# A change to a kernel

A Trainium2 kernel in raw Bass. Each change is traced through the code before it is run; then its result is given, and at the end why.

## The inputs

From the reference program:

~~~python
D_MODEL = 1024
BATCH = 1
SEQ = 256
DEPTH = 2
DEC_BATCH = 1
DEC_SEQ = 256
PAST_LEN = 128
GRID_W = 64
Q_BLOCK = 128
ROPE_THETA = 10000.0
EPS = 1e-6
N_HEADS_A = 8
N_KV_HEADS_A = 2
HEAD_DIM_A = 64
N_HEADS_B = 8
QK_NOPE_DIM = 64
QK_ROPE_DIM = 32
V_DIM_B = 64
Q_LORA = 256
KV_LORA = 128
WIDTH_A = N_HEADS_A * HEAD_DIM_A
WIDTH_B = N_HEADS_B * V_DIM_B
D_MIX = WIDTH_A + WIDTH_B
KV_WIDTH_A = N_KV_HEADS_A * HEAD_DIM_A
D_IN = WIDTH_A + 2 * KV_WIDTH_A + Q_LORA + KV_LORA + QK_ROPE_DIM
D_FF = 2816
CONV_W = 3
N_MOD = 6
kernel_name = "hybrid_gqa_mla_convffn_encoder"
_drawn_inputs = setup_inputs
def setup_inputs(seed: int = 0) -> dict:
    key = jax.random.key(seed)
    ks = jax.random.split(key, 24)
    f32 = jnp.float32
    def nrm(k, shape, scale):
        return jax.random.normal(k, shape, f32) * scale
    def gain(k, shape):
        return 1.0 + 0.02 * jax.random.normal(k, shape, f32)
    return {
        "x_prompt": nrm(ks[0], (BATCH, SEQ, D_MODEL), 1.0),
        "x_sample": nrm(ks[1], (DEC_BATCH, DEC_SEQ, D_MODEL), 1.0),
        "c_prompt": nrm(ks[2], (BATCH, D_MODEL), 1.0),
        "c_sample": nrm(ks[3], (DEC_BATCH, D_MODEL), 1.0),
        "w_ada": nrm(ks[4], (DEPTH, D_MODEL, N_MOD * D_MODEL), 0.02),
        "b_ada": nrm(ks[5], (DEPTH, N_MOD * D_MODEL), 0.01),
        "g_attn": gain(ks[6], (DEPTH, D_MODEL)),
        "w_in": nrm(ks[7], (DEPTH, D_MODEL, D_IN), D_MODEL ** -0.5),
        "g_q_a": gain(ks[8], (DEPTH, HEAD_DIM_A)),
        "g_k_a": gain(ks[9], (DEPTH, HEAD_DIM_A)),
        "g_cq": gain(ks[10], (DEPTH, Q_LORA)),
        "w_uq": nrm(ks[11], (DEPTH, Q_LORA, N_HEADS_B * (QK_NOPE_DIM + QK_ROPE_DIM)), Q_LORA ** -0.5),
        "g_ckv": gain(ks[12], (DEPTH, KV_LORA)),
        "w_ukv": nrm(ks[13], (DEPTH, KV_LORA, N_HEADS_B * (QK_NOPE_DIM + V_DIM_B)), KV_LORA ** -0.5),
        "g_out_a": gain(ks[14], (DEPTH, WIDTH_A)),
        "g_out_b": gain(ks[15], (DEPTH, WIDTH_B)),
        "w_o": nrm(ks[16], (DEPTH, D_MIX, D_MODEL), D_MIX ** -0.5),
        "g_ffn": gain(ks[17], (DEPTH, D_MODEL)),
        "w_up": nrm(ks[18], (DEPTH, D_MODEL, 2 * D_FF), D_MODEL ** -0.5),
        "conv_w": nrm(ks[19], (DEPTH, CONV_W, 2 * D_FF), CONV_W ** -0.5),
        "conv_b": nrm(ks[20], (DEPTH, 2 * D_FF), 0.01),
        "w_down": nrm(ks[21], (DEPTH, D_FF, D_MODEL), D_FF ** -0.5),
        "g_final": gain(ks[22], (D_MODEL,)),
    }
def setup_inputs(seed=0):
    import zlib
    import numpy as np
    out = dict(_drawn_inputs(seed))
    spreads = {}
    factors = {'g_attn': 8.0,
     'g_q_a': 8.0,
     'g_k_a': 8.0,
     'g_cq': 8.0,
     'g_ckv': 6.842,
     'g_out_a': 7.082,
     'g_out_b': 7.209,
     'g_ffn': 5.532,
     'conv_b': 8.0,
     'g_final': 2.821}
    for name, (base, spread) in spreads.items():
        noise = np.random.default_rng([zlib.crc32(name.encode()), seed]).standard_normal(out[name].shape)
        drawn = base * np.exp(spread * noise) if base else spread * noise
        out[name] = __import__('jax').numpy.asarray(drawn.astype(out[name].dtype))
    for name, factor in factors.items():
        out[name] = (out[name] * factor).astype(out[name].dtype)
    return out
~~~

## The kernel

This version passes the check below. Parts that the changes do not touch are left out, as marked.

~~~python
from contextlib import ExitStack
import concourse.bass as bass
import numpy as np
from concourse import mybir
F32 = mybir.dt.float32
F32R = mybir.dt.float32r
ALU = mybir.AluOpType
ACT = mybir.ActivationFunctionType
AX_X = mybir.AxisListType.X
P = 128
D_MODEL = 1024
DEPTH = 2
SEQ = 256
NSEQ = 2
T = NSEQ * SEQ
TT = T // P
KD = D_MODEL // P
# ... lines 18 to 20 left out
HEADS = 8
HD = 64
KV_HEADS = 2
NOPE = 64
ROT = 32
QK_B = NOPE + ROT
Q_LORA = 256
KV_LORA = 128
D_FF = 2816
FT = D_FF // P
N_MOD = 6
C_CQ = 0
C_CKV = C_CQ + Q_LORA
C_KR = C_CKV + KV_LORA
C_Q = C_KR + ROT
# ... lines 36 to 47 stand in the diff
S_UP, S_DOWN = [], []
_at = S_FFN
for _n in GROUPS:
    S_UP.append(_at)
    S_DOWN.append(_at + 2 * _n)
    _at += 2 * _n + KD
SLOTS = _at
# ... lines 55 to 57 left out
PC_GOUT = PC_GFFN + KD
PC_GCQ = PC_GOUT + KD
PC_GCKV = PC_GCQ + 2
PC_BADA = PC_GCKV + 1
PC_CW = PC_BADA + N_MOD * KD
PC_CB = PC_CW + 3 * 2 * FT
NPC = PC_CB + 2 * FT
SHIFT_A, SCALE_A, GATE_A, SHIFT_F, SCALE_F, GATE_F = range(N_MOD)
PAIRS = [("a", s, (p, p + 4)) for s in range(NSEQ) for p in range(4)]
PAIRS += [("b", s, (h, h + 1)) for s in range(NSEQ) for h in range(0, HEADS, 2)]
NP = len(PAIRS)
VW = HD + 1
S_BANK, PT_BANK, QT_BANK, O_BANK = (0, 2), 4, 6, 7
# ... lines 71 to 77 stand in the diff
ADA_RING = 4
HALVED = (4, 5, 6, 7, 8, 10)
# ... lines 80 to 88 stand in the diff
        plan += [(("up", g, i), S_UP[g] + 2 * i, n) for i, n in enumerate(ups[g])]
        plan += [(("down", g, m), S_DOWN[g] + m, n) for m, n in enumerate(downs[g])]
    plan = [((0,) + key, at, n) for key, at, n in plan]
    plan += [((1, "unit", i), SLOTS + S_WO - 1, 1) for i in range(1, KD + 1)]
# ... lines 93 to 96 left out
ADA_SLOT_AT = [0] * KD + [at for _, at, n in ADA_PLAN for _ in range(n)]
# ... lines 98 to 100 left out
def behind(k):
    at = ADA_SLOT_AT[k - ADA_RING]
# ... lines 103 to 112 left out
def plan_banks(L, count):
    use = {}
    def take(key, bank):
        use[key] = (bank, count[bank])
# ... lines 117 to 130 stand in the diff
    take("kat", 7)
    for k in range(KD):
        take(("ot", k), k % 4)
    for m in range(KD):
# ... lines 135 to 146 left out
def encoder_kernel(nc, x_t, c_t, c_rows, w_slots, shift_slots, ada_slots, params, g_qk, g_fin, tables, ident_d, y_t):
    ctx = ExitStack()
    with ctx:
# ... lines 150 to 152 left out
        def put(name, shape, dt=F32, at=None):
            size = 4 * int(np.prod(shape[1:]))
            if at is None:
                at = base[0]
                base[0] += (size + 31) // 32 * 32
            return nc.alloc_sbuf_tensor_at(name, shape, dt, offset=at)
        x = put("x", [P, KD, T])
        at_h = base[0]
        h_hi = put("h_hi", [P, KD, T], F32R)
        h_lo = put("h_lo", [P, KD, T], F32R)
# ... lines 163 to 166 left out
        w_hi = put("w_hi", [P, RING, SLOT], F32R)
        w_lo = put("w_lo", [P, RING, SLOT], F32R)
# ... lines 169 to 171 left out
        at_proj = base[0]
        proj = put("proj", [P, TT, D_IN])
        at_o = base[0]
# ... lines 175 to 180 left out
        par = put("par", [P, DEPTH, NPC])
# ... lines 182 to 184 left out
        ident = put("ident", [P, P])
        ones = put("ones", [P, P])
        eps = put("eps", [P, 1])
# ... lines 188 to 190 left out
        cg = put("cg", [P, 2, 2, HD])
        sg_t = put("sg_t", [P, 2, 2, HD])
        st_lat = put("st_lat", [P, 2, 8])
        st_qk = put("st_qk", [P, 2, 40])
# ... lines 195 to 197 left out
        va = put("va", [P, TT, KV_HEADS, VW])
        part = put("part", [P, 2, KD, NSEQ])
        unread = put("unread", [P, 6 * DEPTH])
        assert base[0] <= nc.sbuf_usable_end, base[0]
        qb = put("qb", [P, TT, HEADS, QK_B], at=at_h)
# ... lines 203 to 206 left out
        ct_hi = put("ct_hi", [P, 3, T], F32R, at=at_att)
        ct_lo = put("ct_lo", [P, 3, T], F32R, at=at_att + 6144)
# ... lines 209 to 211 left out
        ka_t = put("ka_t", [P, T], at=at_att + 24576)
        qb_tmp = put("qb_tmp", [P, TT, HEADS, ROT], at=at_att + 26624)
        junk_o = put("junk_o", [P, 512], at=at_cg)
        shift_row = put("shift_row", [NSEQ, SLOT], at=at_o)
# ... lines 216 to 224 stand in the diff
        ps = ctx.enter_context(nc.psum_tensor("ps", [P, 8, 512], F32))
        def qk_stat(r, h0, nh):
            return st_qk[:, r, :].rearrange("p (t h) -> p t h", t=TT)[:, :, h0:h0 + nh]
# ... lines 228 to 235 left out
        raw_landed = [sem(f"raw_landed{j}") for j in range(RING)]
# ... lines 237 to 245 left out
        full = [sem(f"bank_full{b}") for b in range(8)]
        free = [sem(f"bank_free{b}") for b in range(8)]
# ... lines 248 to 253 left out
        h_ready = sem("h_ready")
        sq_q = sem("sq_q")
        lat_sq = sem("lat_sq")
        lat_ready = sem("lat_ready")
        ct_hi_ready = sem("ct_hi_ready")
        ct_ready = sem("ct_ready")
        qk_sq = sem("qk_sq")
        qk_ms = sem("qk_ms")
        qk_root = sem("qk_root")
# ... lines 263 to 269 left out
        va_ready = sem("va_ready")
# ... lines 271 to 290 left out
        def bank(key):
            return USE[0][key][0]
        def n_use(L, key):
            return USE[L][key][1]
        def wait_full(eng, L, key, plus=0):
            eng.wait_ge(full[bank(key)], n_use(L, key) + 1 + plus)
        def wait_free(eng, L, key, plus=0):
            n = n_use(L, key) + plus
            if type(n) is not int or n > 0:
                eng.wait_ge(free[bank(key)], n)
# ... lines 301 to 305 left out
        def _(sp):
# ... lines 307 to 339 left out
        def _(pool):
# ... lines 341 to 360 left out
            for L in range(DEPTH):
# ... lines 362 to 379 left out
                pool.sem_inc(b_ready, 1)
                lo_slots(L * SLOTS + S_WO + 3, L * SLOTS + SLOTS)
        @block.tensor
        def _(pe):
            mm = nc.tensor.matmul
            pe.sem_inc(slot_free, RING - 1)
            def slot(L, s):
                pe.wait_ge(split_done, L * SLOTS + s + 1)
                return (L * SLOTS + s) % RING
            def product(out, stat, mov, first, last, release=0):
                hh = mm(out, stat[0], mov[0], start=first, stop=False)
                hl = mm(out, stat[0], mov[1], start=False, stop=False)
                if release >= 1:
                    hh.then_inc(slot_free, 1)
                if release >= 2:
                    hl.then_inc(slot_free, 1)
                return mm(out, stat[1], mov[0], start=False, stop=last)
# ... lines 397 to 399 left out
            def norm_sums(L, half):
# ... lines 401 to 405 left out
                if used > 0:
                    pe.wait_ge(free[6], used)
                for t in range(TT):
                    last = mm(ps[:, 6, t:t + 1], ssum[:, t * P:t * P + P], ones[:, 0:1], start=True, stop=True)
                last.then_inc(full[6], 1)
                pe.wait_ge(free[6], used + 1)
                pe.wait_ge(rstd_ready, n + 1)
                for t in range(TT):
                    last = mm(ps[:, 6, t * P:t * P + P], rstd[:, t:t + 1].broadcast_to([P, P]), ident[:], start=True, stop=True)
                last.then_inc(full[6], 1)
# ... lines 416 to 421 stand in the diff
                for t in range(TT):
                    last = nc.tensor.transpose(ps[:, k % 4, t * P:t * P + P], o_sb[:, t, k * P:k * P + P], ident[:])
                last.then_inc(full[k % 4], 1)
            def out_tile(L, m, ks, release):
                j = slot(L, S_WO + m)
                if 0 in ks:
                    wait_free(pe, L, ("wo", m))
# ... lines 429 to 432 left out
                if KD - 1 in ks:
                    last.then_inc(full[4 + m % 2], 1)
            def down_tile(L, g, m, ks, release):
# ... lines 436 to 445 left out
                if n - 1 in ks:
                    last.then_inc(full[bank(key)], 1)
            pe.wait_ge(const_ready, 1)
            pe.wait_ge(c_ready, 1)
            for k in range(KD):
                if k % 4 == 0:
                    pe.wait_ge(shift0_landed[k // 4], 16)
                for b in range(2):
                    last = mm(ps[0:NSEQ, b, :], cact[:, k, :], shift0[:, k, b * 512:(b + 1) * 512], start=(k == 0),
                              stop=(k == KD - 1))
                    if k == KD - 1:
                        last.then_inc(full[b], 1)
            pe.wait_ge(loaded, 16 * N_LOADS)
            pe.wait_ge(row_ready, 1)
            for j in range(KD):
                last = nc.tensor.transpose(ps[:, 7, 2 * j:2 * j + 2], shift_row[:, j * P:(j + 1) * P],
                                           ident[0:NSEQ, 0:NSEQ])
# ... lines 463 to 501 stand in the diff
                    if s == 0:
                        pe.wait_ge(ct_ready, 3 * L + 2)
# ... lines 504 to 513 stand in the diff
                    for t in range(TT):
                        key = ("ukv", s, t)
                        wait_free(pe, L, key)
                        product(ps[:, bank(key), :], [r[:, 2, t * P:t * P + P] for r in (ct_hi, ct_lo)],
                                [r[:, j, s * 512:s * 512 + 512] for r in (w_hi, w_lo)], True, True,
                                int(s == 0 and t == 0)).then_inc(full[bank(key)], 1)
                wait_free(pe, L, "kat")
                pe.wait_ge(qk_ready, len(QK_BLOCKS) * (L + 1))
                for t in range(TT):
                    last = nc.tensor.transpose(ps[:, 7, t * P:t * P + P], proj[:, t, C_K:C_K + P], ident[:])
                last.then_inc(full[7], 1)
                def fill(j, part):
# ... lines 526 to 531 stand in the diff
                        if group == "a":
                            last = nc.tensor.transpose(ps[:, QT_BANK, q * P:q * P + P],
                                                       proj[:, 2 * s + q, C_Q + heads[0] * P:C_Q + heads[0] * P + P],
                                                       ident[:])
# ... lines 536 to 539 left out
                                                       kb[:, 2 * s + q, heads[part], :], ident[:])
                    last.then_inc(qt_full, 1)
                def scores(j):
                    group, s, heads = PAIRS[j]
# ... lines 544 to 553 stand in the diff
                        for q in range(2):
                            if group == "a":
                                st, mv = qk_t[:, j % 2, u, 0, q * P:q * P + P], ka_t[:, s * SEQ:(s + 1) * SEQ]
                            else:
                                st, mv = qk_t[0:QK_B, j % 2, u, 0, q * P:q * P + P], qk_t[0:QK_B, j % 2, u, 1, :]
                            last = mm(ps[:, S_BANK[j % 2] + u, q * SEQ:(q + 1) * SEQ], st, mv, start=True, stop=True)
                    last.then_inc(s_full, 1)
                def prob_transposes(j):
                    if j == 0:
                        for t in range(2, TT):
                            key = ("ukv", 1, t)
                            pe.wait_ge(free[bank(key)], n_use(L, key) + 1)
                    pe.wait_ge(pt_ready, NP * L + j)
                    for u in range(2):
                        for q in range(2):
                            pe.wait_ge(exp_ready, 4 * (NP * L + j) + 2 * u + q + 1)
                            for k in range(2):
                                last = nc.tensor.transpose(ps[:, PT_BANK + u, k * SEQ + q * P:k * SEQ + q * P + P],
                                                           prob[:, j % 2, 2 * u + q, k * P:k * P + P], ident[:])
                    last.then_inc(pt_full, 1)
# ... lines 574 to 580 stand in the diff
                        for q in range(2):
                            for k in range(2):
                                v = va[:, 2 * s + k, u, :] if group == "a" else vb[:, 2 * s + k, heads[u], :]
                                c = (2 * u + q) * VW
# ... lines 585 to 614 left out
                for g, n in enumerate(GROUPS):
                    peeled = 0
                    if g == 0:
                        peeled = 1
                        for k in range(KD):
                            pe.wait_ge(h_ready, 16 * L + 8 + k + 1)
# ... lines 621 to 659 left out
        def _(act):
            A = nc.scalar.activation
# ... lines 662 to 672 left out
            def make_h(L, half):
                sh, sc = (SHIFT_A, SCALE_A) if half == 0 else (SHIFT_F, SCALE_F)
                act.wait_ge(mod_ready, max(ADA_NUMBER[(L, sc)], ADA_NUMBER.get((L, sh), 0)) + 2)
                for k in range(KD):
                    n = 16 * L + 8 * half + k
                    act.wait_ge(xn_ready, n + 1)
                    if n >= 2:
                        act.wait_ge(h_ready, n - 1)
                    for s in range(NSEQ):
                        c = slice(s * SEQ, (s + 1) * SEQ)
                        A(hf[:, k % 2, c], xn[:, k % 2, c], ACT.Identity, bias=mod[:, L, sh, k, s:s + 1],
                          scale=mod[:, L, sc, k, s:s + 1])
                    nc.scalar.drain()
                    nc.scalar.copy(h_hi[:, k, :], hf[:, k % 2, :]).then_inc(h_hi_ready, 1)
            def square_x(k, n):
                A(sq_x[:, n % 2, :], x[:, k, :], ACT.Square).then_inc(sq_ready, 1)
            def hi_slot(j, n, landed):
                act.wait_ge(slot_free, n + 1)
                act.wait_ge(raw_landed[j], landed)
                nc.scalar.copy(w_hi[:, j, :], w_raw[:, j, :]).then_inc(hi_done, 1)
            def split_hi(L, s):
                n = L * SLOTS + s
                if n < DEPTH * SLOTS:
                    hi_slot(n % RING, n, 16 * (n // RING + 1))
            def stats(g, s):
                for t in (2 * s, 2 * s + 1):
                    A(junk_o[:], o_sb[:, t, 512 * g:512 * g + 512], ACT.Square, scale=512 ** -0.5,
                      accum_out=st_o[:, 0, 2 * t + g:2 * t + g + 1])
                    nc.scalar.drain()
            def group_root(g):
                A(st_o[:, 1, g::2], st_o[:, 0, g::2], ACT.Sqrt, bias=eps[:]).then_inc(o_root, 1)
            def output_hi(L, k):
                wait_full(act, L, ("ot", k))
                A(h_hi[:, k, :], ps[:, k % 4, :], ACT.Identity,
                  scale=par[:, L, PC_GOUT + k:PC_GOUT + k + 1]).then_inc(ot_hi_ready, 1)
            act.wait_ge(c_landed, 32)
            A(cact[:], cact[:], ACT.Silu).then_inc(c_ready, 1)
            A(c_all[:], c_all[:], ACT.Silu).then_inc(c_rows_ready, 1)
# ... lines 711 to 716 left out
            for b in range(2):
                act.wait_ge(full[b], 1)
                nc.scalar.copy(shift_row[:, b * 512:(b + 1) * 512], ps[0:NSEQ, b, :])
            nc.scalar.drain()
            act.sem_inc(row_ready, 1)
            for b in range(2):
                act.sem_inc(free[b], 1)
            for s in range(3):
                split_hi(0, s)
# ... lines 726 to 778 stand in the diff
                    for t in tiles:
                        key = ("ukv", s, t)
                        wait_full(act, L, key)
                        to = kb[:, t, :, 0:NOPE] if s == 0 else vb[:, t, :, 0:HD]
                        nc.scalar.copy(to, ps[:, bank(key), :].rearrange("p (h d) -> p h d", h=HEADS)
                                       ).then_inc(free[bank(key)], 1)
# ... lines 785 to 788 left out
                act.sem_inc(free[7], 1)
                act.sem_inc(ka_ready, 1)
                def take_fill(j, part):
                    act.wait_ge(qt_full, FILLS * L + fills_before(j) + part + 1)
# ... lines 793 to 800 left out
                    act.sem_inc(qt_ready, 1)
                for i in range(-1, NP + 1):
# ... lines 803 to 821 left out
                    if 0 <= i < NP:
                        act.wait_ge(max_ready, NP * L + i + 1)
                        for c in range(4):
                            A(prob[:, i % 2, c, :], ps[:, S_BANK[i % 2] + c // 2, (c % 2) * SEQ:(c % 2 + 1) * SEQ],
                              ACT.Exp, bias=nmx[:, i, c:c + 1]).then_inc(exp_ready, 1)
# ... lines 827 to 854 left out
                for g, n in enumerate(GROUPS):
                    first = sum(GROUPS[:g])
                    with act.Fori(0, n // 2) as it:
                        for e in range(2):
                            tile = L * FT + first + e
                            for half in range(2):
# ... lines 861 to 863 left out
                                A(u_sb[:, e, half, :], ps[:, bank(key), :], ACT.Identity,
                                  bias=par[:, L, bass.ds(ft + PC_CB, 1)],
                                  scale=par[:, L, bass.ds(ft + (PC_CW + 2 * FT), 1)]).then_inc(mid_tap, 1)
# ... lines 867 to 890 left out
        def _(dve):
            V = nc.vector
            taken = [KD]
            def ada_at(L, key):
                for _ in range(ADA_TAKES.get((L,) + key, 0)):
                    (ada_half_slot if taken[0] // KD in HALVED else ada_slot)(taken[0] // KD, taken[0] % KD)
                    taken[0] += 1
# ... lines 898 to 915 left out
            def ada_half_slot(n, q):
# ... lines 917 to 921 left out
                for t in range(2):
                    for s in range(NSEQ):
                        V.scalar_tensor_tensor(out=ada_prod[:, 512 * s:512 * s + 512],
                                               in0=ada_raw[:, q % 4, 512 * t:512 * t + 512], scalar=1.0,
                                               in1=ps[:, 6 + s, :], op0=ALU.mult, op1=ALU.mult,
                                               accum_out=part[:, half, 2 * (q % 4) + t, s:s + 1])
# ... lines 928 to 933 left out
            def finish(L, v, total):
                m = mod[:, L, v, :, :]
                bias = par[:, L, PC_BADA + v * KD:PC_BADA + (v + 1) * KD]
# ... lines 937 to 979 left out
            def output_lo(L, k):
# ... lines 981 to 985 left out
                dve.sem_inc(free[k % 4], 1)
                dve.sem_inc(ot_ready, 1)
            def add_square(n):
# ... lines 989 to 991 left out
                dve.sem_inc(sq_q, 1)
            def update_x(L, key, k, v, plus=0, done=True):
# ... lines 994 to 1003 left out
                dve.sem_inc(free[bank(key)], 1)
                if done:
                    dve.sem_inc(x_upd, 1)
            dve.sem_inc(ada_used, 4)
# ... lines 1008 to 1014 left out
            dve.sem_inc(ssum_ready, 1)
            dve.wait_ge(full[7], 1)
            finish(0, SHIFT_A, ps[:, 7, 0:2 * KD].rearrange("p (k s) -> p k s", s=2))
            dve.sem_inc(free[7], 1)
            for L in range(DEPTH):
# ... lines 1020 to 1022 left out
                for w in range(2):
                    g = gqk[:, L, w:w + 1, :]
                    V.tensor_tensor(cg[:, w], cos_a, g.broadcast_to([P, 2, HD]), ALU.mult)
                    for hf_ in range(2):
                        def quarter(ap, f):
                            return ap.rearrange("p e (s f d) -> p e s f d", s=2, f=2)[:, :, :, f, :]
                        V.tensor_tensor(quarter(sg_t[:, w], hf_), quarter(sin_a, hf_),
                                        quarter(g, 1 - hf_).broadcast_to([P, 2, 2, HD // 4]), ALU.mult)
                ada_at(L, ("in", 0))
                dve.wait_ge(lat_sq, L + 1)
# ... lines 1033 to 1044 stand in the diff
                                        rot_view(sin_b[:, e:e + 1, :], f).broadcast_to([P, 2, 2, ROT // 4]), ALU.mult)
                for e in range(2):
# ... lines 1047 to 1094 stand in the diff
                        dve.wait_ge(s_full, NP * L + i + 1)
                        V.tensor_reduce(out=nmx[:, i, :], in_=ps[:, b:b + 2, :].rearrange("p u (q k) -> p (u q) k", q=2),
                                        op=ALU.max, axis=AX_X, negate=True).then_inc(max_ready, 1)
                    if 0 <= i - 2 < NP:
# ... lines 1099 to 1105 left out
                        for u in range(2):
                            col = heads[u] * HD + (512 if group == "b" else 0)
# ... lines 1108 to 1110 left out
                        dve.sem_inc(o_done, 1)
# ... lines 1112 to 1131 left out
                dve.sem_inc(ssum_ready, 1)
                normalise(L, 1)
                c_half[0] = None
                for g, n in enumerate(GROUPS):
                    first = sum(GROUPS[:g])
                    def tile(i, quad):
                        e = i % 2
                        at = 4 * quad + (first + i)
# ... lines 1140 to 1174 left out
                dve.sem_inc(ssum_ready, 1)
            assert taken[0] == N_ADA, taken
            root_inverse(2 * DEPTH)
            dve.wait_ge(full[6], USES[6] + 2)
            for k in range(KD):
                V.scalar_tensor_tensor(out=x[:, k, :], in0=x[:, k, :], scalar=gfin[:, k:k + 1], in1=ps[:, 6, :],
                                       op0=ALU.mult, op1=ALU.mult).then_inc(y_done, 1)
# ... lines 1182 to 1196 left out
def _pack(inp):
# ... lines 1198 to 1211 left out
    slots = np.zeros((DEPTH, SLOTS, P, SLOT), np.float32)
    w_in = f["w_in"]
    wa, kva = HEADS * HD, KV_HEADS * HD
    order = []
    base_cq = wa + 2 * kva
    order += list(range(base_cq, base_cq + Q_LORA + KV_LORA + ROT))
    for p in range(4):
        for g in range(2):
# ... lines 1220 to 1228 stand in the diff
    v = f["w_ukv"].reshape(DEPTH, P, HEADS, 2, HD).transpose(0, 1, 3, 2, 4)
    slots[:, S_UKV] = v.reshape(DEPTH, P, SLOT)
    def by_column_tile(w, k):
        n = w.shape[2] // P
# ... lines 1233 to 1235 left out
    first = 0
# ... lines 1237 to 1243 left out
    par = [_columns(f["g_attn"], KD), _columns(f["g_ffn"], KD),
# ... lines 1245 to 1266 left out
~~~

## The check

Each version is built for the chip and then run in the instruction-level simulator with its race detector on. The run must end, and the outputs must be finite and agree with the reference within bounds. A version can fail by a data race, a semaphore race, a deadlock, NaN or inf, wrong values, a read of memory that it has not written, or a refusal by the build. The simulator fills memory that was never written with NaN and refuses most reads of bytes that still belong to an earlier tile.

## Change 1, to the kernel above

~~~diff
--- before.py
+++ after.py
@@ -36,12 +36,14 @@
 C_K = C_Q + HEADS * HD
 C_V = C_K + KV_HEADS * HD
 D_IN = C_V + KV_HEADS * HD
-CHUNKS = [(C_CQ, 256), (C_CKV, 160), (C_Q, 256), (C_Q + 256, 256), (C_K, 256)]
+CHUNKS = [(C_CQ, Q_LORA + KV_LORA + ROT, 2), (C_Q, HEADS * HD, 2), (C_K, 2 * KV_HEADS * HD, 4)]
+S_CHUNK = [0, KD // 2, KD]
+LAT_BANK = (2, 3, 2)
 SLOT = 1024
 RING = 4
 GROUPS = [8, 8, 6]
 S_IN = 0
-S_UQ = S_IN + 2 * len(CHUNKS)
+S_UQ = S_IN + 10
 S_UKV = S_UQ + 2
 S_WO = S_UKV + 1
 S_FFN = S_WO + KD
@@ -71,7 +73,7 @@
 def fills_before(j):
     return sum(1 if PAIRS[i][0] == "a" else 2 for i in range(j))
 FILLS = fills_before(NP)
-QK_BLOCKS = [(0, 0, 4), (0, 4, 4), (1, 8, 2)]
+QK_BLOCKS = [(0, 0, 8), (1, 8, 2)]
 ORDER = [(0, SCALE_A), (0, GATE_A), (0, SHIFT_F), (0, SCALE_F), (0, GATE_F),
          (1, SHIFT_A), (1, SCALE_A), (1, GATE_A), (1, SCALE_F), (1, SHIFT_F), (1, GATE_F)]
 ADA_NUMBER = {v: n for n, v in enumerate(ORDER)}
@@ -80,9 +82,9 @@
 def ada_half(n, q):
     return (n + q // 4) % 2
 def ada_plan():
-    plan = [(("in", 0), 4, 1), (("in", 1), 8, 1), (("in", 2), 9, 1)]
+    plan = [(("in", 0), 2, 4)]
     plan += [(("unit", i), S_WO - 1, 1) for i in range(1, NP + 1)]
-    plan += [(("wo", m), S_WO + m, 1) for m in range(1, 6)]
+    plan += [(("wo", m), S_WO + m, 1) for m in range(1, 5)]
     ups = [[1] * 8, [1, 2, 1, 2, 1, 2, 1, 1], [2, 1, 1, 1, 1, 1]]
     downs = [[0, 1, 1, 1, 1, 1, 1, 1], [0, 1, 1, 1, 1, 1, 1, 1], [0] * 8]
     for g in range(len(GROUPS)):
@@ -117,14 +119,17 @@
         count[bank] += 1
     take("norm1", 6)
     take("rstd1", 6)
-    for c in range(len(CHUNKS)):
-        for t in range(TT):
-            take(("proj", c, t), t)
+    for t in range(TT):
+        take(("proj", 0, t), t)
+    for t in range(TT):
+        take(("proj", 1, t), 4 + t)
+    for b in range(2):
+        take(("kv", b), b)
     for j in range(3):
-        take(("lat", j), 4 + j)
+        take(("lat", j), LAT_BANK[j])
     for s in range(2):
         for t in range(TT):
-            take(("uq", s, t), t)
+            take(("uq", s, t), 4 + t)
     for s in range(2):
         for t in range(TT):
             take(("ukv", s, t), 4 + t % 2)
@@ -216,9 +221,10 @@
         xn = put("xn", [P, 2, T], at=at_o)
         hf = put("hf", [P, 2, T], at=at_o + 4096)
         sq_x = put("sq_x", [P, 2, T], at=at_o + 10240)
-        sq_qk = put("sq_qk", [P, TT, 4 * HD], at=at_o)
-        rope_tmp = put("rope_tmp", [P, TT, 4 * HD], at=at_o + 4096)
         junk = put("junk", [P, 512], at=at_o + 14336)
+        sq_qk = put("sq_qk", [P, TT, HEADS * HD], at=at_o)
+        rope_tmp = put("rope_tmp", [P, TT, HEADS * HD], at=at_o + 8192)
+        sq_k = put("sq_k", [P, TT, P], at=at_proj)
         u_sb = put("u_sb", [P, 2, 2, T], at=at_proj)
         sil = put("sil", [P, 2, T], at=at_proj + 8192)
         af = put("af", [P, 2, T], at=at_proj + 12288)
@@ -416,6 +422,11 @@
                 if next_key:
                     wait_free(pe, L, next_key)
                     keep_warm(bank(next_key), NORM_WARM)
+            def latent_transposes(L, i):
+                wait_free(pe, L, ("lat", i))
+                for t in range(TT):
+                    last = nc.tensor.transpose(ps[:, LAT_BANK[i], t * P:t * P + P], proj[:, t, i * P:i * P + P], ident[:])
+                last.then_inc(full[LAT_BANK[i]], 1)
             def output_transposes(L, k):
                 pe.wait_ge(o_ready, 2 * L + k // 4 + 1)
                 wait_free(pe, L, ("ot", k))
@@ -463,39 +474,40 @@
             last.then_inc(full[7], 1)
             for L in range(DEPTH):
                 norm_sums(L, 0)
-                for c, (col, width) in enumerate(CHUNKS):
-                    if c == len(CHUNKS) - 1:
+                def part(c, j, k, t, out, first, last, release=0):
+                    _, width, n = CHUNKS[c]
+                    w = [r[:, j, k % n * width:(k % n + 1) * width] for r in (w_hi, w_lo)]
+                    return product(out, [r[:, k, t * P:t * P + P] for r in (h_hi, h_lo)], w, first, last, release)
+                for c in range(2):
+                    for k in range(KD):
+                        if k % 2 == 0:
+                            j = slot(L, S_IN + S_CHUNK[c] + k // 2)
+                        if c == 0:
+                            pe.wait_ge(h_ready, 16 * L + k + 1)
+                        for t in range(TT):
+                            key = ("proj", c, t)
+                            if k == 0:
+                                wait_free(pe, L, key)
+                            last = part(c, j, k, t, ps[:, bank(key), 0:CHUNKS[c][1]], k == 0, k == KD - 1,
+                                        int(k % 2 == 0 and t == 0))
+                            if k == KD - 1:
+                                last.then_inc(full[bank(key)], 1)
+                for t in range(TT):
+                    if t % 2 == 0:
+                        wait_free(pe, L, ("kv", t // 2))
+                    for k in range(KD):
+                        if t == 0 and k % 4 == 0:
+                            slot(L, S_IN + S_CHUNK[2] + k // 4)
+                        j = (L * SLOTS + S_IN + S_CHUNK[2] + k // 4) % RING
+                        last = part(2, j, k, t, ps[:, t // 2, t % 2 * 256:t % 2 * 256 + 256], k == 0, k == KD - 1,
+                                    int(k == 0 and t == 0))
+                    if t % 2 == 1:
+                        last.then_inc(full[t // 2], 1)
+                    if t == 1:
                         pe.wait_ge(lat_ready, L + 1)
-                        for j in range(3):
-                            wait_free(pe, L, ("lat", j))
-                            for t in range(TT):
-                                last = nc.tensor.transpose(ps[:, 4 + j, t * P:t * P + P], proj[:, t, j * P:j * P + P], ident[:])
-                            last.then_inc(full[4 + j], 1)
-                    halves = [0, 0]
-                    def part(k, t, first, last, release=0):
-                        j = halves[k // 4]
-                        w = [r[:, j, (k % 4) * width:(k % 4 + 1) * width] for r in (w_hi, w_lo)]
-                        st = [r[:, k, t * P:t * P + P] for r in (h_hi, h_lo)]
-                        return product(ps[:, t, 0:width], st, w, first, last, release)
-                    if c == 0:
-                        for k in range(KD):
-                            if k % 4 == 0:
-                                halves[k // 4] = slot(L, S_IN + k // 4)
-                            pe.wait_ge(h_ready, 16 * L + k + 1)
-                            for t in range(TT):
-                                if k == 0:
-                                    wait_free(pe, L, ("proj", c, t))
-                                last = part(k, t, k == 0, k == KD - 1, int(k == 0 and t == 0))
-                                if k == KD - 1:
-                                    last.then_inc(full[t], 1)
-                    else:
-                        for t in range(TT):
-                            wait_free(pe, L, ("proj", c, t))
-                            for k in range(KD):
-                                if t == 0 and k % 4 == 0:
-                                    halves[k // 4] = slot(L, S_IN + 2 * c + k // 4)
-                                last = part(k, t, k == 0, k == KD - 1, 2 * int(k == 0 and t == 0))
-                            last.then_inc(full[t], 1)
+                        for i in range(2):
+                            latent_transposes(L, i)
+                latent_transposes(L, 2)
                 width = 4 * QK_B
                 for s in range(2):
                     j = slot(L, S_UQ + s)
@@ -504,10 +516,10 @@
                     for t in range(TT):
                         wait_free(pe, L, ("uq", s, t))
                         for k in range(2):
-                            last = product(ps[:, t, 0:width], [r[:, k, t * P:t * P + P] for r in (ct_hi, ct_lo)],
+                            last = product(ps[:, 4 + t, 0:width], [r[:, k, t * P:t * P + P] for r in (ct_hi, ct_lo)],
                                            [r[:, j, k * width:(k + 1) * width] for r in (w_hi, w_lo)], k == 0, k == 1,
                                            (1 + int(s == 0)) * int(k == 0 and t == 0))
-                        last.then_inc(full[t], 1)
+                        last.then_inc(full[4 + t], 1)
                 def expand_kv(s):
                     j = slot(L, S_UKV)
                     pe.wait_ge(ct_ready, 3 * L + 3)
@@ -526,6 +538,9 @@
                     group, s, heads = PAIRS[j]
                     n = FILLS * L + fills_before(j) + part
                     pe.wait_ge(qt_ready, n)
+                    if j == 0:
+                        key = ("uq", 1, QT_BANK - 4)
+                        pe.wait_ge(free[QT_BANK], n_use(L, key) + 1)
                     if group == "b" and j == NP // 2 and part == 0:
                         pe.wait_ge(b_ready, L + 1)
                     for q in range(2):
@@ -544,10 +559,11 @@
                     pe.wait_ge(qt_ready, FILLS * L + fills_before(j + 1))
                     if j == 0:
                         pe.wait_ge(ka_ready, L + 1)
-                    if j < 2:
-                        for t in range(S_BANK[j], S_BANK[j] + 2):
-                            key = ("uq", 1, t)
-                            pe.wait_ge(free[bank(key)], n_use(L, key) + 1)
+                    if j == 0:
+                        for b in range(2):
+                            pe.wait_ge(free[b], n_use(L, ("kv", b)) + 1)
+                    elif j == 1:
+                        pe.wait_ge(ct_ready, 3 * L + 3)
                     else:
                         pe.wait_ge(exp_ready, 4 * (NP * L + j - 1))
                     for u in range(2):
@@ -574,7 +590,7 @@
                 def outputs(j):
                     group, s, heads = PAIRS[j]
                     if j == 0:
-                        pe.wait_ge(va_ready, L + 1)
+                        pe.wait_ge(va_ready, 2 * L + 2)
                     pe.wait_ge(o_done, NP * L + j)
                     pe.wait_ge(pt_ready, NP * L + j + 1)
                     for u in range(2):
@@ -726,53 +742,49 @@
             for L in range(DEPTH):
                 root_of_norm(n_use(L, "norm1") + 1, 2 * L)
                 make_h(L, 0)
-                split_hi(L, 3)
-                for c, (col, width) in enumerate(CHUNKS):
-                    for t in range(TT):
-                        wait_full(act, L, ("proj", c, t))
-                        if col == C_K:
-                            nc.scalar.copy(proj[:, t, C_K:C_V], ps[:, t, 0:P])
-                            nc.scalar.copy(va[:, t, :, 0:HD], ps[:, t, P:2 * P].rearrange("p (g d) -> p g d", g=2))
-                            nc.scalar.drain()
-                            act.sem_inc(free[t], 1)
-                        else:
-                            nc.scalar.copy(proj[:, t, col:col + width], ps[:, t, 0:width]).then_inc(free[t], 1)
-                    if col == C_K:
-                        act.sem_inc(va_ready, 1)
-                    if c == 1:
-                        nc.scalar.drain()
-                        for t in range(TT):
-                            A(junk[:, 0:Q_LORA], proj[:, t, C_CQ:C_CQ + Q_LORA], ACT.Square, scale=Q_LORA ** -0.5,
-                              accum_out=st_lat[:, 0, t:t + 1])
-                            nc.scalar.drain()
-                            A(junk[:, 0:KV_LORA], proj[:, t, C_CKV:C_CKV + KV_LORA], ACT.Square,
-                              scale=KV_LORA ** -0.5, accum_out=st_lat[:, 0, 4 + t:5 + t])
-                            nc.scalar.drain()
-                        A(st_lat[:, 1, :], st_lat[:, 0, :], ACT.Sqrt, bias=eps[:]).then_inc(lat_sq, 1)
-                    if c >= 2:
-                        w, h0, nh = QK_BLOCKS[c - 2]
-                        n = len(QK_BLOCKS) * L + c - 2
-                        nc.scalar.drain()
-                        A(sq_qk[:, :, 0:nh * HD], proj[:, :, C_Q + h0 * HD:C_Q + (h0 + nh) * HD],
-                          ACT.Square).then_inc(qk_sq, 1)
-                        act.wait_ge(qk_ms, n + 1)
-                        A(qk_stat(1, h0, nh), qk_stat(0, h0, nh), ACT.Sqrt, bias=eps[:],
-                          scale=1.0 / HD).then_inc(qk_root, 1)
-                    if c == len(CHUNKS) - 2:
-                        for j in range(3):
-                            wait_full(act, L, ("lat", j))
-                            A(ct_hi[:, j, :], ps[:, 4 + j, :], ACT.Identity,
-                              scale=par[:, L, PC_GCQ + j:PC_GCQ + j + 1]).then_inc(ct_hi_ready, 1)
-                    if c < len(CHUNKS) - 1:
-                        for s in range(2):
-                            split_hi(L, 2 * c + 4 + s)
+                for s in range(3, 7):
+                    split_hi(L, s)
+                for t in range(TT):
+                    wait_full(act, L, ("proj", 0, t))
+                    A(junk[:, 0:Q_LORA], ps[:, t, 0:Q_LORA], ACT.Square, scale=Q_LORA ** -0.5,
+                      accum_out=st_lat[:, 0, t:t + 1])
+                    nc.scalar.drain()
+                    A(junk[:, 0:KV_LORA], ps[:, t, Q_LORA:Q_LORA + KV_LORA], ACT.Square, scale=KV_LORA ** -0.5,
+                      accum_out=st_lat[:, 0, 4 + t:5 + t])
+                    nc.scalar.drain()
+                A(st_lat[:, 1, :], st_lat[:, 0, :], ACT.Sqrt, bias=eps[:]).then_inc(lat_sq, 1)
+                for s in range(7, 11):
+                    split_hi(L, s)
+                def root_of_heads(b):
+                    _, h0, nh = QK_BLOCKS[b]
+                    act.wait_ge(qk_ms, len(QK_BLOCKS) * L + b + 1)
+                    A(qk_stat(1, h0, nh), qk_stat(0, h0, nh), ACT.Sqrt, bias=eps[:], scale=1.0 / HD).then_inc(qk_root, 1)
+                def latent_hi(i):
+                    wait_full(act, L, ("lat", i))
+                    A(ct_hi[:, i, :], ps[:, LAT_BANK[i], :], ACT.Identity,
+                      scale=par[:, L, PC_GCQ + i:PC_GCQ + i + 1]).then_inc(ct_hi_ready, 1)
+                for t in range(TT):
+                    wait_full(act, L, ("proj", 1, t))
+                    A(sq_qk[:, t, :], ps[:, 4 + t, :], ACT.Square).then_inc(qk_sq, 1)
+                split_hi(L, 11)
+                root_of_heads(0)
+                for i in range(2):
+                    latent_hi(i)
+                for b in range(2):
+                    wait_full(act, L, ("kv", b))
+                    kv2 = ps[:, b, :].rearrange("p (t c) -> p t c", t=2)
+                    A(sq_k[:, 2 * b:2 * b + 2, :], kv2[:, :, 0:P], ACT.Square).then_inc(qk_sq, 1)
+                    nc.scalar.copy(va[:, 2 * b:2 * b + 2, :, 0:HD],
+                                   kv2[:, :, P:2 * P].rearrange("p t (g d) -> p t g d", g=2)).then_inc(va_ready, 1)
+                latent_hi(2)
+                root_of_heads(1)
                 for s in range(2):
                     split_hi(L, S_UQ + 2 + s)
                 for s in range(2):
                     for t in range(TT):
                         wait_full(act, L, ("uq", s, t))
-                        A(qb[:, t, 4 * s:4 * s + 4, :], ps[:, t, 0:4 * QK_B].rearrange("p (h d) -> p h d", h=4),
-                          ACT.Identity, scale=QK_B ** -0.5).then_inc(free[t], 1)
+                        A(qb[:, t, 4 * s:4 * s + 4, :], ps[:, 4 + t, 0:4 * QK_B].rearrange("p (h d) -> p h d", h=4),
+                          ACT.Identity, scale=QK_B ** -0.5).then_inc(free[4 + t], 1)
                     if s == 0:
                         split_hi(L, S_UQ + 4)
                 def take_kv(s, tiles):
@@ -1033,12 +1045,12 @@
                 V.reciprocal(st_lat[:, 0, :], st_lat[:, 1, :])
                 V.drain()
                 for t in range(TT):
-                    V.tensor_scalar(proj[:, t, C_CQ:C_CKV], proj[:, t, C_CQ:C_CKV], st_lat[:, 0, t:t + 1], None, ALU.mult)
-                    V.tensor_scalar(proj[:, t, C_CKV:C_KR], proj[:, t, C_CKV:C_KR], st_lat[:, 0, 4 + t:5 + t], None,
+                    V.tensor_scalar(proj[:, t, C_CQ:C_CKV], ps[:, t, C_CQ:C_CKV], st_lat[:, 0, t:t + 1], None, ALU.mult)
+                    V.tensor_scalar(proj[:, t, C_CKV:C_KR], ps[:, t, C_CKV:C_KR], st_lat[:, 0, 4 + t:5 + t], None,
                                     ALU.mult)
                 V.drain()
                 dve.sem_inc(lat_ready, 1)
-                kr = proj[:, :, C_KR:C_KR + ROT]
+                kr = ps[:, 0:TT, C_KR:C_KR + ROT]
                 for e in range(2):
                     for f in range(2):
                         V.tensor_tensor(rot_view(kr_tmp[:, e::2, :], f), rot_view(kr[:, e::2, :], 1 - f),
@@ -1047,48 +1059,70 @@
                     V.tensor_tensor(kr_rot[:, e::2, :], kr[:, e::2, :], cos_b[:, e:e + 1, :].broadcast_to([P, 2, ROT]),
                                     ALU.mult)
                 V.drain()
+                for t in range(TT):
+                    dve.sem_inc(free[t], 1)
                 V.tensor_tensor(kr_rot[:], kr_rot[:], kr_tmp[:], ALU.add).then_inc(kr_ready, 1)
-                for n, (w, h0, nh) in enumerate(QK_BLOCKS, len(QK_BLOCKS) * L):
-                    dve.wait_ge(qk_sq, n + 1)
+                def latent_lo(i):
+                    dve.wait_ge(ct_hi_ready, 3 * L + i + 1)
+                    V.scalar_tensor_tensor(out=ct_lo[:, i, :], in0=ps[:, LAT_BANK[i], :],
+                                           scalar=par[:, L, PC_GCQ + i:PC_GCQ + i + 1],
+                                           in1=ct_hi[:, i, :].bitcast(F32), op0=ALU.mult, op1=ALU.subtract)
+                    V.drain()
+                    dve.sem_inc(free[LAT_BANK[i]], 1)
+                    dve.sem_inc(ct_ready, 1)
+                def head_tile(b, t):
+                    if b == 0:
+                        return ps[:, 4 + t, :]
+                    return ps[:, t // 2, t % 2 * 256:t % 2 * 256 + P]
+                def rotate(b):
+                    w, h0, nh = QK_BLOCKS[b]
+                    def view(ap, f):
+                        return ap.rearrange("p (h s f d) -> p h s f d", s=2, f=2, d=HD // 4)[:, :, :, f, :]
+                    for t in range(TT):
+                        for f in range(2):
+                            tb = sg_t[:, w, t % 2:t % 2 + 1, :].rearrange("p o (s f d) -> p o s f d", s=2, f=2)[:, :, :, f, :]
+                            V.tensor_tensor(view(rope_tmp[:, t, 0:nh * HD], f), view(head_tile(b, t), 1 - f),
+                                            tb.broadcast_to([P, nh, 2, HD // 4]), ALU.mult)
+                    V.drain()
+                    dve.wait_ge(qk_sq, 6 * L + (TT if b == 0 else TT + 2))
+                    for t in range(TT):
+                        xv = head_tile(b, t).rearrange("p (h d) -> p h d", d=HD)
+                        V.tensor_tensor(xv, xv, cg[:, w, t % 2:t % 2 + 1, :].broadcast_to([P, nh, HD]), ALU.mult)
                     V.tensor_reduce(out=qk_stat(0, h0, nh),
-                                    in_=sq_qk[:, :, 0:nh * HD].rearrange("p t (h d) -> p t h d", d=HD),
+                                    in_=(sq_qk if b == 0 else sq_k)[:].rearrange("p t (h d) -> p t h d", d=HD),
                                     op=ALU.add, axis=AX_X)
                     V.drain()
                     dve.sem_inc(qk_ms, 1)
-                    blk = proj[:, :, C_Q + h0 * HD:C_Q + (h0 + nh) * HD]
                     for t in range(TT):
-                        for f in range(2):
-                            def view(ap, f):
-                                return ap.rearrange("p (h s f d) -> p h s f d", s=2, f=2, d=HD // 4)[:, :, :, f, :]
-                            tb = sg_t[:, w, t % 2:t % 2 + 1, :].rearrange("p o (s f d) -> p o s f d", s=2, f=2)[:, :, :, f, :]
-                            V.tensor_tensor(view(rope_tmp[:, t, 0:nh * HD], f), view(blk[:, t, :], 1 - f),
-                                            tb.broadcast_to([P, nh, 2, HD // 4]), ALU.mult)
+                        V.tensor_tensor(head_tile(b, t), head_tile(b, t), rope_tmp[:, t, 0:nh * HD], ALU.add)
+                def scale_heads(b):
+                    w, h0, nh = QK_BLOCKS[b]
+                    dve.wait_ge(qk_root, len(QK_BLOCKS) * L + b + 1)
+                    V.reciprocal(qk_stat(0, h0, nh), qk_stat(1, h0, nh))
                     V.drain()
                     for t in range(TT):
-                        xv = blk[:, t, :].rearrange("p (h d) -> p h d", d=HD)
-                        V.tensor_tensor(xv, xv, cg[:, w, t % 2:t % 2 + 1, :].broadcast_to([P, nh, HD]), ALU.mult)
-                    V.drain()
-                    V.tensor_tensor(blk, blk, rope_tmp[:, :, 0:nh * HD], ALU.add)
-                    dve.wait_ge(qk_root, n + 1)
-                    V.reciprocal(qk_stat(0, h0, nh), qk_stat(1, h0, nh))
-                    V.drain()
-                    blk4 = blk.rearrange("p t (h d) -> p t h d", d=HD)
-                    V.tensor_tensor(blk4, blk4, st_qk[:, 0, :].rearrange("p (t h o) -> p t h o", t=TT, o=1)[
-                        :, :, h0:h0 + nh, :].broadcast_to([P, TT, nh, HD]), ALU.mult)
+                        V.tensor_tensor(proj[:, t, C_Q + h0 * HD:C_Q + (h0 + nh) * HD].rearrange("p (h d) -> p h d", d=HD),
+                                        head_tile(b, t).rearrange("p (h d) -> p h d", d=HD),
+                                        st_qk[:, 0, :].rearrange("p (t h o) -> p t h o", t=TT, o=1)[:, t, h0:h0 + nh, :]
+                                        .broadcast_to([P, nh, HD]), ALU.mult)
                     V.drain()
                     dve.sem_inc(qk_ready, 1)
-                    if n % len(QK_BLOCKS) == 0:
-                        ada_at(L, ("in", 1))
-                    if n % len(QK_BLOCKS) == 1:
-                        for j in range(3):
-                            dve.wait_ge(ct_hi_ready, 3 * L + j + 1)
-                            V.scalar_tensor_tensor(out=ct_lo[:, j, :], in0=ps[:, 4 + j, :],
-                                                   scalar=par[:, L, PC_GCQ + j:PC_GCQ + j + 1],
-                                                   in1=ct_hi[:, j, :].bitcast(F32), op0=ALU.mult, op1=ALU.subtract)
-                            V.drain()
-                            dve.sem_inc(free[4 + j], 1)
-                            dve.sem_inc(ct_ready, 1)
-                        ada_at(L, ("in", 2))
+                for t in range(TT):
+                    wait_full(dve, L, ("proj", 1, t))
+                rotate(0)
+                scale_heads(0)
+                for t in range(TT):
+                    dve.sem_inc(free[4 + t], 1)
+                for i in range(2):
+                    latent_lo(i)
+                for b in range(2):
+                    wait_full(dve, L, ("kv", b))
+                rotate(1)
+                latent_lo(2)
+                scale_heads(1)
+                dve.wait_ge(va_ready, 2 * L + 2)
+                for b in range(2):
+                    dve.sem_inc(free[b], 1)
                 for i in range(NP + 2):
                     if i < NP:
                         b = S_BANK[i % 2]
@@ -1220,9 +1254,10 @@
             order += list(range((p + 4 * g) * HD, (p + 4 * g + 1) * HD))
     order += list(range(wa, wa + 2 * kva))
     w_in = w_in[:, :, order]
-    for c, (col, width) in enumerate(CHUNKS):
-        v = w_in[:, :, col:col + width].reshape(DEPTH, 2, 4, P, width).transpose(0, 1, 3, 2, 4)
-        slots[:, S_IN + 2 * c:S_IN + 2 * c + 2, :, 0:4 * width] = v.reshape(DEPTH, 2, P, 4 * width)
+    for c, (col, width, n) in enumerate(CHUNKS):
+        v = w_in[:, :, col:col + width].reshape(DEPTH, KD // n, n, P, width).transpose(0, 1, 3, 2, 4)
+        at = S_IN + S_CHUNK[c]
+        slots[:, at:at + KD // n, :, 0:n * width] = v.reshape(DEPTH, KD // n, P, n * width)
     width = 4 * QK_B
     v = f["w_uq"].reshape(DEPTH, 2, P, 2, width).transpose(0, 3, 2, 1, 4)
     slots[:, S_UQ:S_UQ + 2, :, 0:2 * width] = v.reshape(DEPTH, 2, P, 2 * width)
~~~

### Trace

1. The hunks in order.
- `CHUNKS` becomes three (416, 512 and 256 wide); `S_CHUNK` and `LAT_BANK = (2, 3, 2)` are new, and `S_UQ` stays 10.
- `QK_BLOCKS` has two entries.
- `ada_plan` has four takes at ("in", 0) and four at "wo".
- `plan_banks`: proj 0 on banks 0-3, proj 1 on 4-7, kv on 0-1, lat on 2, 3, 2, uq on 4-7.
- `sq_qk` and `rope_tmp` grow to 8192 bytes each at `at_o`; `sq_k` is new at `at_proj`.
- PE: `latent_transposes`, new projection loops, uq on `4 + t`, and waits for j == 0, j == 1 and `va_ready`.
- ACT: squares come straight from PSUM; q and k are no longer copied to `proj`.
- DVE: latents, rope and scaling read PSUM; latents and scaling write `proj`.
- `_pack` uses the new slot layout.

2. Does the packing match the slots? Chunk 0 has n = 2, so 2·416 = 832 ≤ 1024 over four slots (0-3). Chunk 1 has 2·512 = 1024 over slots 4-7. Chunk 2 has 4·256 = 1024 over slots 8-9. PE indexes `k % n * width` in slot `S_CHUNK[c] + k // n`, which agrees with the reshape. Each output fits one bank: 416, 512, and two tiles of 256.

3. Do ring releases still add up? Before: 1 + 4·2 = 9 for ten slots. After: 4 + 4 + 1 = 9. A release at a slot's first product stands for the slot before it. The kv loop holds slots 8 and 9 for all t and releases once; uq s == 0 releases 2. ACT's `split_hi(L, 10)` needs 11 counts in layer 0: 3 initial plus 8 from slots 0-7, reached without further ACT work. `split_hi(L, 11)` needs the ninth, from kv t = 0, which needs only banks 0-1 freed by DVE after kr. No stall here.

4. Do the other counts agree? ADA takes: 4 + 4 replaces 3 + 5, the same total. `qk_sq` rises 4 + 2 = 6 per layer, and DVE waits for 6L + 4, then 6L + 6. `va_ready` rises 2 per layer, matching `2 * L + 2`. `qk_ms` and `qk_root` count two blocks. Bank 2 is used as proj 0, lat 0, lat 2, each with one full and one free; DVE frees it in the kr part and in `latent_lo`. The counts hold.

5. Could the engines wait in a circle? PE's lat 2 needs bank 2 freed by `latent_lo(0)`, which follows `scale_heads(0)`. That needs `qk_root`, which ACT gives after `qk_ms`. DVE's `rotate(1)` needs kv full, which PE gives before lat 2, and ACT's k squares, which come before ACT's `latent_hi(2)`. Then `latent_lo(2)` follows. The chain ends.

6. Overlays at `at_o`: `rope_tmp` spans bytes 8192-16383, over `sq_x` and `junk`. ACT wrote `junk` before the `lat_sq` increment, with drains, and DVE passed `dve.wait_ge(lat_sq, L + 1)` earlier. `sq_qk` covers `xn` and `hf`; ACT writes it after `wait_full` of proj 1, whose products come after PE's waits on all eight `h_ready` counts of the half. The lines that increment `h_ready` are left out; nothing printed points to a fault.

7. Overlay at `at_proj`: `sq_k = put("sq_k", [P, TT, P], at=at_proj)` takes 4·128·4 = 2048 bytes, i.e. elements 0-511 of each partition. `proj` is [P, 4, 1184] from the same offset, so `sq_k` is exactly `proj[:, 0, 0:512]`. That covers cq (0-255), ckv (256-383), the kr columns (384-415) and, since `C_Q` = 416, the first 96 q columns of tile 0. Are those bytes dead when ACT writes `sq_k`?

8. The b = 0 square writes `sq_k[:, 0:2]`, elements 0-255. Their reader is PE's `latent_transposes` 0 and 1. ACT has run `latent_hi(0)` and `latent_hi(1)`, each behind `wait_full(act, L, ("lat", i))`, so those reads are over. That half is ordered.

9. The b = 1 square writes `sq_k[:, 2:4]`, elements 256-511. Its waits are `wait_full(act, L, ("kv", 1))` and what ACT passed before. PE increments `full[1]` at t = 3, and only after the t loop does it run `latent_transposes(L, 2)`, which for t = 0 reads `proj[:, 0, 256:384]`. Those are the bytes of `sq_k[:, 2, :]`. ACT's only wait on that transpose, `latent_hi(2)`, comes after the square. PE's wait there is `wait_free` on bank 2, an increment from DVE in `latent_lo(0)`, which does not follow ACT's kv squares. Nothing orders ACT's write against PE's read. If the write lands first, the ckv of tile 0 is replaced by squares of k.

10. The q columns: DVE's `scale_heads(0)` writes `proj[:, 0, 416:512]` after `qk_root`. ACT gives `qk_root` and goes on to `latent_hi` and the kv squares, with no wait on `qk_ready`. So `sq_k[:, 3, 32:128]` and those q columns are two unordered writes to the same bytes. One result is lost: either q of tile 0 holds k squares when `fill` transposes it, or `rotate(1)` sums scaled q values as squares of k.

11. PSUM sharing: `rotate(0)` reads banks 4-7 while ACT may still square them, as its `qk_sq` wait comes only before the in-place multiply. In `rotate(1)`, `qk_sq` at 6L + 6 lets DVE write columns 0-127 of bank 1 while ACT's second `va` copy reads columns 128-255 and the next tile's. The Trainium skill's PSUM page says two engines on one bank and quadrant collide even on disjoint columns. This is a second unordered access, though whether the simulator checks banks for reads is not shown.

12. Weighing: slots, counts and waits hold, and nothing hangs. The overlay of `sq_k` on live `proj` columns lacks ordering in every layer: against PE's third latent transpose, and against DVE's scaled q. The race detector should meet this before any values are compared; wrong values would follow otherwise. The forecast is a data race.

Verdict before the run: it fails with a data race (chance of passing: 4 in 100).

### Result

The version failed with a data race.

~~~text
PsumBankConflict: PSUM bank conflict (core 0): DVE READ(ps) and the earlier Activation READ(ps) both use PSUM bank 4, partitions 0-31, and nothing orders them: the earlier instruction is Activation instruction #58 and engine DVE is only synchronized with Activation instructions through #54.
Prior Instruction I-6025 : ACT Activation wait:S[bank_full4]>=1 out=[dt.float32@sq_qk_103_set:[[2048, 128], [1, 512]]] in=[dt.float32@ps_set+2048:[[4096, 128], [1, 512]], 0, 1, 0] func=ActivationFunctionType.Square  update:S[qk_sq]++1
Current Instruction I-8219 : DVE TensorTensor wait:S[bank_full7]>=2 out=[dt.float32@rope_tmp_104_set:[[2048, 128], [32, 16], [1, 16]]] in=[dt.float32@ps_set+2064:[[4096, 128], [32, 16], [1, 16]], dt.float32@sg_t_77_set:[[256, 128], [0, 8], [32, 2], [1, 16]]] op=AluOpType.mult 
~~~

## Trying a fix

Step 11 found it: I-8219, the first layer's `rotate(0)`, reads bank 4 at `ps+2064` beside Activation #58's square. The `qk_sq` wait must precede DVE's reads, and `va_ready` must precede `rotate(1)`. Steps 9 and 10's `sq_k` overlay needs dead bytes, which `at_o` has.

~~~diff
--- before.py
+++ after.py
@@ -225,5 +225,5 @@
         sq_qk = put("sq_qk", [P, TT, HEADS * HD], at=at_o)
         rope_tmp = put("rope_tmp", [P, TT, HEADS * HD], at=at_o + 8192)
-        sq_k = put("sq_k", [P, TT, P], at=at_proj)
+        sq_k = put("sq_k", [P, TT, P], at=at_o)
         u_sb = put("u_sb", [P, 2, 2, T], at=at_proj)
         sil = put("sil", [P, 2, T], at=at_proj + 8192)
@@ -1076,4 +1076,5 @@
                     return ps[:, t // 2, t % 2 * 256:t % 2 * 256 + P]
                 def rotate(b):
+                    dve.wait_ge(qk_sq, 6 * L + (TT if b == 0 else TT + 2))
                     w, h0, nh = QK_BLOCKS[b]
                     def view(ap, f):
@@ -1085,5 +1086,4 @@
                                             tb.broadcast_to([P, nh, 2, HD // 4]), ALU.mult)
                     V.drain()
-                    dve.wait_ge(qk_sq, 6 * L + (TT if b == 0 else TT + 2))
                     for t in range(TT):
                         xv = head_tile(b, t).rearrange("p (h d) -> p h d", d=HD)
@@ -1118,8 +1118,8 @@
                 for b in range(2):
                     wait_full(dve, L, ("kv", b))
+                dve.wait_ge(va_ready, 2 * L + 2)
                 rotate(1)
                 latent_lo(2)
                 scale_heads(1)
-                dve.wait_ge(va_ready, 2 * L + 2)
                 for b in range(2):
                     dve.sem_inc(free[b], 1)
~~~

DVE now touches banks 4-7 and 0-1 only after ACT's reads. ACT gives both counts before it waits on anything from `rotate(1)`, so no circle arises. `sq_k` reuses the first 2048 bytes of `sq_qk`, whose reduction ended before `qk_ms`, on which `root_of_heads(0)` waits. Counts and space stay unchanged. The remaining risk is an ordering fault in the left-out lines, chiefly in Pool, that this first message hid; a pass is more likely. Chance of passing: 77 in 100.

The patched version passed the check.

The run confirms that with the two moved waits and the new offset of `sq_k` no conflict or other fault is left for the check; the version was not run on a chip. The `qk_sq` move cures the reported fault, but DVE's first multiply now waits for all four squares, though each bank needs only the square of its own tile. The `va_ready` move and `sq_k` at `at_o` rest on the code's ordering; no run tested either alone. The change's PSUM reads stay.

## Why change 1 failed

The rule that decides is one of banks, not of bytes or of writes: the Trainium skill's PSUM page counts two engines' reads of one bank and quadrant at once as a collision that returns wrong data. On a chip, reads that overlap in this way would raise the collision error and could return wrong data; this was not run. Before the change ACT copied the projections to `proj`, and DVE waited for `qk_sq` and then worked from SBUF, so it did not touch these banks for the heads.

The trace in hindsight. The trace reached the outcome mainly by another cause, the `sq_k` overlay. Step 11 did name the reported pair, "`rotate(0)` reads banks 4-7 while ACT may still square them", but ranked it second. Its doubt "whether the simulator checks banks for reads" is settled: it does, and it stopped there first.

The overlay of steps 7-10 recounts correctly from the printed lines and is likely a real race, but no run showed it. The patched version removes it by placing `sq_k` at `at_o`, over bytes of `sq_qk` that `rotate(0)` has finished reducing before `qk_ms` lets ACT go on. It also removes step 11's `rotate(1)` conflict, by waiting for `va_ready` first.

Step 3 is false in "needs only banks 0-1 freed": the product of kv t = 0 that makes the release waits for bank 0, not for bank 1, and also for slot 8. Step 6 rested partly on left-out `h_ready` lines.

To carry over. When a change makes a second engine read PSUM directly instead of an SBUF copy, check that each of its accesses to a bank and quadrant, reads included, is ordered before or after every access that the other engine makes there.
